# A change to a kernel

A Trainium2 kernel in raw Bass. Each change is traced through the code before it is run; then its result is given, and at the end why.

## The inputs

From the reference program:

~~~python
D_MODEL = 1024
BATCH = 1
SEQ = 512
DEPTH = 1
HEAD_DIM = 64
N_HEADS_NSA = 8
N_KV_NSA = 2
G_NSA = N_HEADS_NSA // N_KV_NSA
N_HEADS_SWA = 8
N_KV_SWA = 2
G_SWA = N_HEADS_SWA // N_KV_SWA
D_NSA = N_HEADS_NSA * HEAD_DIM
D_SWA = N_HEADS_SWA * HEAD_DIM
D_MIX = D_NSA + D_SWA
N_HEADS_TOTAL = N_HEADS_NSA + N_HEADS_SWA
KV_NSA = N_KV_NSA * HEAD_DIM
KV_SWA = N_KV_SWA * HEAD_DIM
N_NSA_BRANCHES = 3
IN_SPLITS = (D_NSA,) + (KV_NSA,) * (2 * N_NSA_BRANCHES) + (N_HEADS_NSA * N_NSA_BRANCHES, D_SWA, KV_SWA, KV_SWA)
N_IN = sum(IN_SPLITS)
CMP_LEN = 32
CMP_STRIDE = 16
CMP_HIDDEN = 256
SEL_LEN = 64
SEL_TOPK = 16
SEL_CHUNK = 64
NSA_WINDOW = 512
SWA_WINDOW = 128
BLOCK_Q = 128
N_EXPERTS = 16
N_GROUPS = 4
EXPERTS_PER_GROUP = N_EXPERTS // N_GROUPS
TOP_K = 2
D_EXPERT = 512
EPS = 1e-6
NEG_INF = -1e30
ATTN_SCALE = HEAD_DIM ** -0.5
kernel_name = 'hybrid_nsa_swa_sink_grouped_moe_adaln'
~~~

The reference program's inputs, by name, type and shape:

~~~text
x: float32 [1, 512, 1024]
c: float32 [1, 1024]
w_router: float32 [1024, 16]
ada_w: float32 [1, 1024, 6144]
ada_b: float32 [1, 6144]
norm1_g: float32 [1, 1024]
norm2_g: float32 [1, 1024]
w_in: float32 [1, 1024, 2072]
w_out: float32 [1, 1024, 1024]
nsa_q_gain: float32 [1, 64]
nsa_k_gain: float32 [1, 3, 64]
cmp_pos_k: float32 [1, 32, 64]
cmp_pos_v: float32 [1, 32, 64]
cmp_w1_k: float32 [1, 2048, 256]
cmp_w2_k: float32 [1, 256, 64]
cmp_w1_v: float32 [1, 2048, 256]
cmp_w2_v: float32 [1, 256, 64]
swa_q_gain: float32 [1, 64]
swa_k_gain: float32 [1, 64]
swa_sinks: float32 [1, 8]
beta_nsa: float32 [1, 512]
beta_swa: float32 [1, 512]
moe_w1: float32 [1, 16, 1024, 512]
moe_w3: float32 [1, 16, 1024, 512]
moe_w2: float32 [1, 16, 512, 1024]
~~~

## The kernel

This version passes the check below. Parts that the changes do not touch are left out, as marked.

~~~python
from contextlib import ExitStack
import concourse.bass as bass
from concourse import mybir
ALU = mybir.AluOpType
ACT = mybir.ActivationFunctionType
AX = mybir.AxisListType
F32 = mybir.dt.float32
BF16 = mybir.dt.bfloat16
I32 = mybir.dt.int32
U32 = mybir.dt.uint32
P = 128
T, D = 512, 1024
TT = T // P
KD = D // P
DH = 64
HN, HS, KV = 8, 8, 2
GQ = HN // KV
AUG = DH + 2
CMP_LEN, CMP_STRIDE, CMP_HID = 32, 16, 256
NC = (T - CMP_LEN) // CMP_STRIDE + 1
SWA_WINDOW = 128
NE, NG, EPG, DE = 16, 4, 4, 512
EPS = 1e-6
NEG = -1e30
C_QN, C_KC, C_VC, C_KSL, C_VSL, C_KW, C_VW, C_GATE, C_QS, C_KS, C_VS = (
# ... lines 26 to 29 left out
MAXB = (2 * T) // P + NE - 1
def decoder_layer(nc, x, c, w_router, ada_w, ada_b, norm1_g, norm2_g, w_in, w_out, nsa_q_gain, nsa_k_gain,
                  cmp_pos_k, cmp_pos_v, cmp_w1_k, cmp_w2_k, cmp_w1_v, cmp_w2_v, swa_q_gain, swa_k_gain,
                  swa_sinks, beta_nsa, beta_swa, moe_w1, moe_w3, moe_w2, out, taps=None):
# ... lines 34 to 36 left out
    with ctx:
        def sb(name, shape, dt=F32):
            return ctx.enter_context(nc.sbuf_tensor(name, shape, dt))
        def sem(name):
            return ctx.enter_context(nc.semaphore(name))
        x_sb = sb("x_sb", [P, TT, D])
        norm_x = sb("norm_x", [P, TT, D])
        featT = sb("featT", [P, KD, T])
        ring = sb("ring", [P, 2, 12288])
# ... lines 46 to 48 left out
        gate2_row = sb("gate2_row", [P, D])
# ... lines 50 to 59 left out
        ident = sb("ident", [P, P])
# ... lines 61 to 65 left out
        mod_col = sb("mod_col", [P, 4 * KD])
# ... lines 67 to 69 left out
        junk = stage[:, 0, 0:D]
        hstat = sb("hstat", [P, TT, N_R])
        hrstd = sb("hrstd", [P, TT, N_R])
        att = stage[:, :, :].rearrange("p b n -> p (b n)")
        def view(at, *shape):
            n = 1
            for d in shape:
                n *= d
            v = att[:, at[0]:at[0] + n]
            at[0] += n
            if len(shape) == 2:
                v = v.rearrange("p (a b) -> p a b", a=shape[0])
            if len(shape) == 3:
                v = v.rearrange("p (a b c) -> p a b c", a=shape[0], b=shape[1])
            return v
        at = [0]
        qhat = view(at, 2, TT, AUG)
        qT = view(at, 2, T)
        probs = view(at, 4, T)
        probsT = view(at, 2, T)
        zT = probs.rearrange("p a b -> p (a b)")[:, 0:2 * T].rearrange("p (a b) -> p a b", a=2)
        kchat = view(at, KV, AUG)
        assert at[0] <= 6144
# ... lines 93 to 106 left out
        squares = norm_x[:, :, :].rearrange("p i (c n) -> p (i c) n", c=2)
        cmpmask = sb("cmpmask", [P, TT, NC])
        causal = sb("causal", [P, P], BF16)
        before = sb("before", [P, P], BF16)
        allmask = sb("allmask", [P, P], BF16)
        tpos = sb("tpos", [P, TT])
        tpos_i = sb("tpos_i", [P, TT], I32)
        cpos = sb("cpos", [P, 1])
        cpos_i = sb("cpos_i", [P, 1], I32)
# ... lines 116 to 119 left out
        sums = sb("sums", [P, 4, 2])
        fac = sb("fac", [P, 4, 2])
        esink = sb("esink", [P, 4, 2])
        kcss = sb("kcss", [P, 4])
        cmp_w1 = ring[:, 0, 0:CMP_LEN * CMP_HID].rearrange("p (l n) -> p l n", l=CMP_LEN)
# ... lines 125 to 132 stand in the diff
        aff, first, second, gate, cand, aff2 = [view(at, TT, NE) for _ in range(6)]
        top1, top2, gscore, gsel, gcand = [view(at, TT, NG) for _ in range(5)]
        orstd = view(at, 2 * TT)
# ... lines 136 to 142 stand in the diff
        S2 = [ctx.enter_context(nc.psum_tensor(f"score{i}", [P, 2, 512], F32)) for i in range(2)]
        banks = [S2[0][:, 0, :], S2[0][:, 1, :], S2[1][:, 0, :], S2[1][:, 1, :]]
        banks += [ctx.enter_context(nc.psum_tensor(f"bank{i}", [P, 512], F32))[:, :] for i in range(4, 8)]
        s_small = sem("s_small")
        s_x = sem("s_x")
# ... lines 148 to 179 left out
        s_out = sem("s_out")
# ... lines 181 to 255 left out
        r_xh = sem("r_xh")
        r_tr = sem("r_tr")
        r_ev_a = sem("r_ev_a")
        r_ev_v = sem("r_ev_v")
        r_lg = sem("r_lg")
        r_lm = sem("r_lm")
# ... lines 262 to 275 stand in the diff
        ada_t = ada_w[0].rearrange("(k p) n -> k p n", p=P)
        win_t = w_in[0].rearrange("(k p) n -> p k n", p=P)
        def REST(eng, body, last=GQ):
            with eng.Fori(1, last) as i:
                body(i, False)
        KSRC = [(C_KSL, R_KSL, 2), (C_KW, R_KW, 3), (C_KS, R_KS, 5)]
        V_COL = {0: C_VSL, 1: C_VW, 2: C_VS}
        def swap_kv(cols, swapped):
            if swapped:
                return cols.rearrange("p (v s d) -> p s v d", v=KV, s=2)
            return cols.rearrange("p (s v d) -> p s v d", v=KV, s=2)
# ... lines 287 to 292 stand in the diff
            sp.dma_start(vrow[0:8, :], c.rearrange("a (r n) -> (a r) n", n=P)).then_inc(s_small, 16)
            sp.dma_start(vrow[8:16, :], norm1_g.rearrange("a (r n) -> (a r) n", n=P)).then_inc(s_small, 16)
            sp.dma_start(vrow[16:24, :], norm2_g.rearrange("a (r n) -> (a r) n", n=P)).then_inc(s_small, 16)
            for b in range(2):
                half = slice(b * GQ * DH, (b + 1) * GQ * DH)
                sp.dma_start(vrow[24:28, b * DH:(b + 1) * DH], beta_nsa[0, half].rearrange("(i d) -> i d", d=DH)).then_inc(s_small, 16)
                sp.dma_start(vrow[28:32, b * DH:(b + 1) * DH], beta_swa[0, half].rearrange("(i d) -> i d", d=DH)).then_inc(s_small, 16)
            sp.dma_start(pos_row[:, 0:DH], cmp_pos_k[0]).then_inc(s_small, 16)
            sp.dma_start(pos_row[:, DH:P], cmp_pos_v[0]).then_inc(s_small, 16)
            def load_ada(n):
                g, k = n // KD, n % KD
                if n >= 3:
                    sp.wait_ge(s_ada_used, n - 2)
                sp.dma_start(stage[:, n % 3, :], ada_t[k, :, g * 2048:(g + 1) * 2048]).then_inc(s_ada_w[n % 3], 16)
            for n in range(3):
                load_ada(n)
            sp.dma_start(x_sb[:], x_t).then_inc(s_x, 16)
            for n in range(3, KD):
                load_ada(n)
            for g, (c0, w) in enumerate(W_GROUPS[:3]):
                sp.dma_start(w_stage[:, g, :, 0:w], win_t[:, :, c0:c0 + w]).then_inc(s_win[g], 16)
            for n in range(KD, 3 * KD):
                load_ada(n)
            sp.wait_ge(s_pj, 5 * TT)
            for n, (w1, w2) in enumerate(((cmp_w1_k, cmp_w2_k), (cmp_w1_v, cmp_w2_v))):
# ... lines 318 to 323 stand in the diff
                    rows = w_out[0, g * 512 + b * 256:g * 512 + (b + 1) * 256, :]
                    sp.dma_start(w_out_sb[b * DH:(b + 1) * DH, 4 * g:4 * g + 4, :], rows.rearrange("(i d) n -> d i n", d=DH)).then_inc(s_wo, 16)
            def load_expert(e, b):
                for m, w in enumerate((moe_w1, moe_w3, moe_w2)):
                    sp.dma_start(exp_w[b][m], w[0, bass.ds(e, 1)].rearrange("a (k p) n -> p (a k) n", p=P)).then_inc(e_w[b], 16)
            sp.wait_ge(w_pv, 16)
# ... lines 330 to 347 stand in the diff
                step.n += 1
                ins.then_inc(s_act, 1)
                act.wait_ge(s_act, step.n)
            step.n = 0
            gains = [nsa_q_gain[0:1], nsa_k_gain[0, 0:1], nsa_k_gain[0, 1:2], nsa_k_gain[0, 2:3], swa_q_gain[0:1], swa_k_gain[0:1]]
            for n, g in enumerate(gains):
                act.dma_start(gain_row[n:n + 1, 0:DH], g).then_inc(s_small, 16)
            act.dma_start(sinks[:], swa_sinks.broadcast_to([P, HS])).then_inc(s_sinks, 16)
# ... lines 356 to 359 left out
            nc.scalar.activation(cond_e[:], vcol[:, 0:8], ACT.Exp, scale=-1.0).then_inc(s_ce, 1)
            act.wait_ge(s_x, 16)
            for i in range(TT):
                nc.scalar.activation(norm_x[:, i, :], x_sb[:, i, :], ACT.Square, accum_out=ssq[:, i:i + 1]).then_inc(s_ssq, 1)
            act.wait_ge(s_modc, 1)
            for k in range(1, KD, 2):
                act.wait_ge(s_tr, k + 1)
                nc.scalar.activation(featT[:, k, :], banks[k % 4][:], ACT.Identity, scale=mod_col[:, k:k + 1],
                                     bias=mod_col[:, 8 + k:9 + k]).then_inc(s_u_a, 1)
            for g, (c0, n) in enumerate(W_GROUPS):
                for i in range(1, TT, 2):
                    act.wait_ge(s_pj, g * TT + i + 1)
                    lo = 0
                    if g == 1:
                        lo = 2 * P
                        nc.scalar.activation(swap_kv(proj[:, i, C_KC:C_KC + lo], True), swap_kv(banks[4 + i][:, 0:lo], False), ACT.Copy)
                    nc.scalar.activation(proj[:, i, c0 + lo:c0 + n], banks[4 + i][:, lo:n], ACT.Copy).then_inc(s_pje_a, 1)
                act.wait_ge(s_pje_v, 2 * (g + 1))
                act.wait_ge(s_pje_a, 2 * (g + 1))
                at0, c1, w1 = [(0, C_QN, 512), (0, C_KSL, 128), (512, C_KW, 128), (2048, C_QS, 512), (1024, C_KS, 128)][g]
                if g == 1:
                    act.wait_ge(s_hred, 1)
                nc.scalar.activation(sqf[:, at0:at0 + TT * w1].rearrange("p (i n) -> p i n", i=TT), proj[:, :, c1:c1 + w1],
# ... lines 383 to 387 left out
            nc.scalar.activation(gates[:], proj[:, :, C_GATE:C_GATE + 3 * HN], ACT.Exp, scale=-1.0).then_inc(s_gexp, 1)
            for n in range(6):
                act.wait_ge(s_kt, n + 1)
                nc.scalar.activation(kT[0:AUG, n, :], banks[n % 2][0:AUG, :], ACT.Copy,
                                     scale=gain_col[:, KSRC[n // 2][2]:KSRC[n // 2][2] + 1]).then_inc(s_kT, 1)
            for n in range(2):
                act.wait_ge(s_zt, n + 1)
                nc.scalar.activation(zT[:, n, :], banks[2 + n][:], ACT.Copy).then_inc(s_zT, 1)
# ... lines 396 to 404 left out
            nc.scalar.activation(kcT[0:AUG, :, :], banks[6][0:AUG, 0:KV * NC].rearrange("p (a n) -> p a n", a=KV), ACT.Copy,
                                 scale=gain_col[:, 1:2]).then_inc(s_kcT, 1)
            def queries_T(i, b, qt, qT_sem, gain):
                act.wait_ge(qt, 2 * i + b + 1)
                nc.scalar.activation(qT[0:AUG, b, :], banks[7][0:AUG, :], ACT.Copy, scale=gain_col[:, gain:gain + 1]).then_inc(qT_sem, 1)
            def out_T(i, chunk, beta, sem):
                nc.scalar.activation(squares[:, bass.ds(i + chunk, 1), :].rearrange("p a n -> p (a n)"), banks[6][:], ACT.Square)
                nc.scalar.activation(featT[:, bass.ds(i + chunk, 1), :].rearrange("p a n -> p (a n)"), banks[6][:], ACT.Copy,
                                     scale=vcol[:, bass.ds(i + beta, 1)]).then_inc(sem, 1)
            def pT_out(g, q, fresh):
# ... lines 415 to 418 left out
                nc.scalar.activation(probsT[:, 1, 0:w], banks[5][:, 0:w], ACT.Copy).then_inc(n_pT_a, 1)
            def nsa(i, first):
                queries_T(i, 0, n_qt, n_qT, 0)
                queries_T(i, 1, n_qt, n_qT, 0)
                for u in range(8):
# ... lines 424 to 433 left out
                    for r in range(2):
                        ins = nc.scalar.activation(probs[:, 2 * b + r, 0:w], S2[b][:, r, 0:w], ACT.Exp,
                                                   bias=nmax[:, b, r:r + 1], accum_out=sums[:, b, r:r + 1])
# ... lines 437 to 441 left out
                    if u in (5, 6):
                        act.wait_ge(n_pct, 2 * i + u - 4)
                        nc.scalar.activation(pcT[0:NC, :], banks[7][0:NC, :], ACT.Copy).then_inc(n_pcT, 1)
# ... lines 445 to 450 left out
            def swa_evac(g, fresh):
# ... lines 452 to 454 left out
                nc.scalar.activation(probsT[:, 1, :], banks[5][:], ACT.Copy).then_inc(w_pT_a, 1)
            def swa(i, first):
                queries_T(i, 0, w_qt, w_qT, 4)
                queries_T(i, 1, w_qt, w_qT, 4)
                for u in range(4):
# ... lines 460 to 462 left out
                    for q in range(2):
                        nc.scalar.activation(probs[:, u, q * 2 * P:(q + 1) * 2 * P], banks[u][:, q * 2 * P:(q + 1) * 2 * P],
                                                   ACT.Exp, bias=nmax[:, u, q:q + 1], accum_out=sums[:, u, q:q + 1])
                    nc.scalar.activation(esink[:, u, :], nmax[:, u, 0:2], ACT.Exp,
                                         bias=sinks[:, bass.ds(i + GQ * (u % 2), 1)]).then_inc(w_p, 1)
# ... lines 468 to 477 left out
            def scaled(j):
# ... lines 479 to 481 left out
                nc.scalar.activation(o_tmp[:, j % 2, :], banks[2 * (j % 2)], ACT.Copy, scale=orstd[:, j // 2:j // 2 + 1]).then_inc(o_a, 1)
            def squares2(i):
                act.wait_ge(o_x, 2 * i + 2)
                nc.scalar.activation(junk2, x_sb[:, i, :], ACT.Square, accum_out=ssq2[:, i:i + 1]).then_inc(r_sq, 1)
                act.wait_ge(r_sq, i + 1)
            def u2_out(i):
                act.wait_ge(r_tr, i + 1)
                for k in range(4):
                    m = nc.scalar.activation(featT[:, 4 + k, i * P:(i + 1) * P], banks[5 + 2 * (i % 2)][:, k * P:(k + 1) * P],
                                             ACT.Identity, scale=mod_col[:, 20 + k:21 + k], bias=mod_col[:, 28 + k:29 + k])
# ... lines 492 to 496 left out
                if j % 2 == 1 and j >= 5:
                    u2_out((j - 5) // 2)
            squares2(3)
            u2_out(2)
# ... lines 501 to 518 stand in the diff
            nc.gpsimd.memset(acc[:, 0, :], 0.0).then_inc(s_acc0, 1)
            nc.gpsimd.memset(acc[:, 1, :], 0.0).then_inc(s_acc0, 1)
            nc.gpsimd.memset(ones[:], 1.0).then_inc(s_gp, 1)
            nc.gpsimd.memset(gain_row[:, DH:AUG], 1.0).then_inc(s_const, 1)
            nc.gpsimd.memset(minus_half[:], -0.5).then_inc(s_gp, 1)
            pool.wait_ge(s_gp, 3)
            nc.gpsimd.affine_select(out=ident[:], in_=ident[:], compare_op=ALU.not_equal, fill=1.0, base=0,
                                    pattern=[[-1, P]], channel_multiplier=1).then_inc(s_const, 1)
            pool.wait_ge(s_const, 2)
            nc.gpsimd.tensor_copy(identb[:], ident[:]).then_inc(s_const, 1)
# ... lines 529 to 534 left out
            nc.gpsimd.iota(tpos_i[:], pattern=[[P, TT]], base=0, channel_multiplier=1)
            nc.gpsimd.iota(cpos_i[:], pattern=[[0, 1]], base=CMP_LEN - 1, channel_multiplier=CMP_STRIDE).then_inc(s_poolc, 1)
            pool.wait_ge(s_poolc, 1)
            nc.gpsimd.affine_select(out=causal[:], in_=causal[:], compare_op=ALU.is_ge, fill=NEG, base=0,
                                    pattern=[[-1, P]], channel_multiplier=1)
            nc.gpsimd.affine_select(out=before[:], in_=before[:], compare_op=ALU.is_gt, fill=NEG, base=0,
                                    pattern=[[1, P]], channel_multiplier=-1)
            nc.gpsimd.affine_select(out=cmpmask[:], in_=cmpmask[:], compare_op=ALU.is_ge, fill=NEG, base=1 - CMP_LEN,
                                    pattern=[[P, TT], [-CMP_STRIDE, NC]], channel_multiplier=1)
            nc.gpsimd.affine_select(out=rowok[:], in_=rowok[:], compare_op=ALU.is_ge, fill=0.0, base=1 - CMP_LEN,
                                    pattern=[[P, TT]], channel_multiplier=1)
# ... lines 546 to 548 left out
            for h in range(HN + HS):
                slope = (slopes_nsa + slopes_swa)[h]
                nc.gpsimd.memset(augq[:, h, :, 0], slope)
                ins = nc.gpsimd.tensor_scalar(augq[:, h, :, 1], tpos[:], -slope, None, ALU.mult)
# ... lines 553 to 562 left out
            pool.wait_ge(s_hms, 1)
            nc.gpsimd.tensor_tensor(hrstd[:].rearrange("p i r -> p (i r)"), hrstd[:].rearrange("p i r -> p (i r)"),
                                    minus_half[:], ALU.pow).then_inc(s_hrs, 1)
            pool.wait_ge(s_kcms, 1)
            nc.gpsimd.tensor_tensor(kcss[0:NC, 0:2], kcss[0:NC, 0:2], minus_half[0:NC, 0:2], ALU.pow).then_inc(s_kcrs, 1)
# ... lines 568 to 578 stand in the diff
                step.n += 1
                ins.then_inc(s_dve, 1)
                dve.wait_ge(s_dve, step.n)
            step.n = 0
            dve.wait_ge(s_small_t, 1)
# ... lines 584 to 587 left out
            step(nc.vector.tensor_scalar(cond_e[:], cond_e[:], 1.0, None, ALU.add))
            step(nc.vector.reciprocal(cond_e[:], cond_e[:]))
            step(nc.vector.tensor_tensor(cond[:], cond_e[:], vcol[:, 0:8], ALU.mult))
            def ada(n):
                g, k = n // KD, n % KD
# ... lines 593 to 600 left out
                nc.vector.scalar_tensor_tensor(out=acc[:, g % 2, :], in0=stage[:, n % 3, :], scalar=cond[:, k:k + 1],
                                               in1=acc[:, g % 2, :], op0=ALU.mult, op1=ALU.add).then_inc(s_ada_used, 1)
# ... lines 603 to 605 left out
            nc.vector.tensor_scalar(rstd[:], ssq[:], 1.0 / D, EPS, ALU.mult, ALU.add).then_inc(s_ms, 1)
            dve.wait_ge(s_rs, 1)
            for i in range(TT):
                nc.vector.tensor_scalar(norm_x[:, i, :], x_sb[:, i, :], rstd[:, i:i + 1], None, ALU.mult).then_inc(s_nx, 1)
            for n in range(4, KD):
                ada(n)
            dve.wait_ge(s_mod, 1)
            nc.vector.scalar_tensor_tensor(out=mod_col[:, 0:8], in0=banks[7][:, 8:16], scalar=1.0, in1=vcol[:, 8:16],
                                           op0=ALU.add, op1=ALU.mult)
            nc.vector.tensor_copy(mod_col[:, 8:16], banks[7][:, 0:8]).then_inc(s_modc, 1)
            dve.wait_ge(s_modc, 1)
            for k in range(0, KD, 2):
                dve.wait_ge(s_tr, k + 1)
                nc.vector.tensor_scalar(featT[:, k, :], banks[k % 4][:], mod_col[:, k:k + 1], mod_col[:, 8 + k:9 + k],
                                        ALU.mult, ALU.add).then_inc(s_u_v, 1)
            n = KD
            for g, (c0, w) in enumerate(W_GROUPS):
                for i in range(0, TT, 2):
                    dve.wait_ge(s_pj, g * TT + i + 1)
                    lo = 0
                    if g == 1:
                        lo = 2 * P
                        nc.vector.tensor_copy(swap_kv(proj[:, i, C_KC:C_KC + lo], True), swap_kv(banks[4 + i][:, 0:lo], False))
                    nc.vector.tensor_copy(proj[:, i, c0 + lo:c0 + w], banks[4 + i][:, lo:w]).then_inc(s_pje_v, 1)
                    if i == 0 and g > 0:
                        dve.wait_ge(s_sq, g)
                        at0, r0, nh = [(0, R_QN, 8), (0, R_KSL, 2), (512, R_KW, 2), (2048, R_QS, 8)][g - 1]
                        nc.vector.tensor_reduce(hstat[:, :, r0:r0 + nh], sq_heads(at0, nh), AX.X, ALU.add).then_inc(s_hred, 1)
                    for _ in range(2):
                        if n < 3 * KD:
                            ada(n)
                            n += 1
                            if n == 2 * KD:
# ... lines 639 to 641 left out
                                nc.vector.tensor_copy(mod_col[:, 24:32], banks[2][:, 0:8]).then_inc(s_modc, 1)
                            if n == 3 * KD:
# ... lines 644 to 646 left out
                                nc.vector.scalar_tensor_tensor(
                                    out=mod_col[:, 16:24], in0=banks[2][:, 0:8], scalar=1.0, in1=vcol[:, 16:24],
                                    op0=ALU.add, op1=ALU.mult).then_inc(s_modc, 1)
            dve.wait_ge(s_sq, 5)
            nc.vector.tensor_reduce(hstat[:, :, R_KS:R_KS + 2], sq_heads(1024, 2), AX.X, ALU.add).then_inc(s_hred, 1)
            dve.wait_ge(s_hred, 5)
            nc.vector.tensor_scalar(hrstd[:], hstat[:], 1.0 / DH, EPS, ALU.mult, ALU.add).then_inc(s_hms, 1)
# ... lines 654 to 661 left out
            g4 = gates[:].rearrange("p i (h b) -> p i h b", b=3)
            step(nc.vector.tensor_tensor(g4[:, :, :, 0], g4[:, :, :, 0], rowok[:].unsqueeze(2).broadcast_to([P, TT, HN]), ALU.mult))
            dve.wait_ge(s_hrs, 1)
            for n in range(6):
# ... lines 666 to 669 left out
                nc.vector.tensor_tensor(khat[:, n % 2, :, 0:DH], proj[:, :, c0 + v * DH:c0 + (v + 1) * DH],
                                        hrstd[:, :, r0 + v:r0 + v + 1].broadcast_to([P, TT, DH]), ALU.mult).then_inc(s_khat, 1)
            dve.wait_ge(s_zT, 2)
            for v in range(KV):
                win = zT[:, v, 0:NC * CMP_STRIDE].rearrange("p (n l) -> p l n", l=CMP_STRIDE)
                win2 = zT[:, v, CMP_STRIDE:CMP_STRIDE + NC * CMP_STRIDE].rearrange("p (n l) -> p l n", l=CMP_STRIDE)
                for half, w in ((0, win), (1, win2)):
                    lo = half * CMP_STRIDE
                    ins = nc.vector.tensor_tensor(blk[:, lo:lo + CMP_STRIDE, v * NC:(v + 1) * NC], w,
# ... lines 679 to 686 left out
            nc.vector.tensor_scalar(kcss[0:NC, 0:2], kcss[0:NC, 0:2], 1.0 / DH, EPS, ALU.mult, ALU.add).then_inc(s_kcms, 1)
# ... lines 688 to 699 left out
            def chain(ins, sem, base):
                chain.n += 1
                ins.then_inc(sem, 1)
                dve.wait_ge(sem, base + chain.n)
# ... lines 704 to 720 left out
            PER_NSA, PER_SWA = 22, 12
            def nsa(i, first):
                chain.n = 0
                base = PER_NSA * i
                for u in range(8):
                    b, q = u % 2, u // 2
                    w = P * (q + 1)
                    if u == 2:
# ... lines 729 to 733 left out
                        nc.vector.tensor_tensor(scm[:].rearrange("p b i n -> p (b i) n"), scm[:].rearrange("p b i n -> p (b i) n"),
                                                cmax[:].rearrange("p b i -> p (b i)").unsqueeze(2).broadcast_to([P, 2 * TT, NC]),
                                                ALU.add).then_inc(n_scx, 1)
                    dve.wait_ge(n_s, 8 * i + u + 1)
                    nc.vector.tensor_reduce(nmax[:, b, 0:2], S2[b][:, :, 0:w], AX.X, ALU.max, negate=True).then_inc(n_m, 1)
# ... lines 739 to 742 left out
                    if u == 4:
# ... lines 744 to 746 left out
                        for c2 in range(2):
                            ins = nc.vector.tensor_tensor(cfac[:, c2, :], cfac[:, c2, :], gate_cols(i, c2, 0, 1).rearrange(
                                "p i a -> p (i a)"), ALU.mult)
                        chain(ins, n_chain, base)
                        nc.vector.tensor_tensor(ecm[:].rearrange("p b i n -> p (b i) n"), ecm[:].rearrange("p b i n -> p (b i) n"),
                                                cfac[:].rearrange("p b i -> p (b i)").unsqueeze(2).broadcast_to([P, 2 * TT, NC]),
                                                ALU.mult).then_inc(n_ew, 1)
# ... lines 754 to 778 left out
            def swa_evac(g, u, fresh):
# ... lines 780 to 782 left out
                lo = P if u < 2 else 0
                nc.vector.tensor_copy(probsT[:, 0, lo:512], banks[4][:, lo:512]).then_inc(w_pT_v, 1)
            def swa(i, first):
                chain.n = 0
                base = PER_SWA * i
                for u in range(4):
# ... lines 789 to 792 left out
                    nc.vector.tensor_scalar(nmax[:, u, 0:2], nmax[:, u, 0:2], sinks[:, bass.ds(i + GQ * b, 1)], -1.0,
                                            ALU.max, ALU.mult).then_inc(w_m, 1)
# ... lines 795 to 811 left out
            for n in range(1, 4):
                nc.vector.tensor_tensor(squares[:, 4, :], squares[:, 4, :], squares[:, 4 + n, :], ALU.add).then_inc(o_sq, 1)
                dve.wait_ge(o_sq, 2 * n - 1)
                nc.vector.tensor_tensor(squares[:, 0, :], squares[:, 0, :], squares[:, n, :], ALU.add).then_inc(o_sq, 1)
                dve.wait_ge(o_sq, 2 * n)
            dve.wait_ge(o_ssq, 1)
            nc.vector.tensor_scalar(orstd, banks[7][:, 0:2 * TT], 1.0 / 512, EPS, ALU.mult, ALU.add).then_inc(o_ms, 1)
            dve.wait_ge(o_rs, 1)
            chain.n = 0
            def residual1(j):
                i, h = j // 2, slice((j % 2) * 512, (j % 2 + 1) * 512)
                dve.wait_ge(o_a, j + 1)
                t = o_tmp[:, j % 2, :]
                chain(nc.vector.scalar_tensor_tensor(out=t, in0=banks[2 * (j % 2) + 1], scalar=orstd[:, TT + i:TT + i + 1], in1=t,
                                                     op0=ALU.mult, op1=ALU.add), r_chain, 0)
                chain(nc.vector.tensor_tensor(t, t, gate1_row[:, h], ALU.mult), r_chain, 0)
                nc.vector.tensor_tensor(x_sb[:, i, h], x_sb[:, i, h], t, ALU.add).then_inc(o_x, 1)
            def norm2(i):
                dve.wait_ge(r_sq, i + 1)
                nc.vector.tensor_scalar(rstd2[:, i:i + 1], ssq2[:, i:i + 1], 1.0 / D, EPS, ALU.mult, ALU.add).then_inc(r_ms, 1)
                dve.wait_ge(r_rs, i + 1)
                dve.wait_ge(o_x, 2 * i + 2)
                nc.vector.tensor_scalar(norm_x[:, i, :], x_sb[:, i, :], rstd2[:, i:i + 1], None, ALU.mult).then_inc(r_xh, 1)
            def u2_out(i):
                dve.wait_ge(r_tr, i + 1)
                for k in range(4):
                    m = nc.vector.tensor_scalar(featT[:, k, i * P:(i + 1) * P], banks[4 + 2 * (i % 2)][:, k * P:(k + 1) * P],
                                                mod_col[:, 16 + k:17 + k], mod_col[:, 24 + k:25 + k], ALU.mult, ALU.add)
# ... lines 840 to 849 left out
            def ch(ins):
                chain(ins, r_chain, 0)
            def g4(v):
                return v.rearrange("p i (g e) -> p (i g) e", e=EPG)
            def flat(v):
                return v.rearrange("p i g -> p (i g)")
            def over(v, n):
                return v.unsqueeze(2).broadcast_to([P, v.shape[1], n])
            dve.wait_ge(r_lg, TT)
            dve.wait_ge(s_desc, 1)
            lg = banks[0][:, 0:TT * NE].rearrange("p (i e) -> p i e", i=TT)
            ch(nc.vector.tensor_reduce(lmax, lg, AX.X, ALU.max, negate=True))
            nc.vector.tensor_tensor(aff, lg, over(lmax, NE), ALU.add).then_inc(r_lm, 1)
            dve.wait_ge(r_ex, 1)
            ch(nc.vector.tensor_reduce(lsum, aff, AX.X, ALU.add))
            ch(nc.vector.reciprocal(lsum, lsum))
            ch(nc.vector.tensor_tensor(aff, aff, over(lsum, NE), ALU.mult))
            def first_max(onehot, scores, best, work, count):
                ch(nc.vector.tensor_reduce(best, scores, AX.X, ALU.max))
                ch(nc.vector.tensor_tensor(work, scores, over(best, EPG), ALU.is_equal))
                ch(nc.vector.tensor_tensor(work, work, descend.unsqueeze(1).broadcast_to([P, count, EPG]), ALU.mult))
                ch(nc.vector.tensor_reduce(flat(cmax4)[:, 0:count], work, AX.X, ALU.max))
                ch(nc.vector.tensor_tensor(onehot, work, over(flat(cmax4)[:, 0:count], EPG), ALU.is_equal))
            first_max(g4(first), g4(aff), flat(top1), g4(cand), TT * NG)
            ch(nc.vector.scalar_tensor_tensor(out=aff2, in0=first, scalar=-4.0, in1=aff, op0=ALU.mult, op1=ALU.add))
# ... lines 875 to 916 stand in the diff
            pe.wait_ge(s_small, N_SMALL)
            nc.tensor.transpose(banks[0][:, 0:32], vrow[0:32, :], ident[0:32, 0:32])
            nc.tensor.transpose(banks[1][0:AUG, 0:6], gain_row[:, :], ident[0:6, 0:6])
            nc.tensor.transpose(banks[2][:, 0:CMP_LEN], pos_row[:, :], ident[0:CMP_LEN, 0:CMP_LEN]).then_inc(s_small_t, 1)
            pe.wait_ge(s_cols, 1)
            pe.wait_ge(s_nx, TT)
            def x_transposes(k):
                if k >= 4:
                    pe.wait_ge(s_u_v if k % 2 == 0 else s_u_a, k // 2 - 1)
                for i in range(TT):
                    m = nc.tensor.transpose(banks[k % 4][:, i * P:(i + 1) * P], norm_x[:, i, k * P:(k + 1) * P], ident[:])
# ... lines 928 to 930 left out
            pe.wait_ge(s_ada_used, KD)
# ... lines 932 to 934 left out
            for k in range(4, KD):
                x_transposes(k)
            pe.wait_ge(s_u_v, KD // 2)
            pe.wait_ge(s_u_a, KD // 2)
            def project(g, i):
# ... lines 940 to 944 left out
                elif i == 3:
                    pe.wait_ge(s_modc, 1)
                for k in range(KD):
                    m = nc.tensor.matmul(banks[4 + i][:, 0:n], featT[:, k, i * P:(i + 1) * P], w_stage[:, g % 3, k, 0:n],
                                         start=(k == 0), stop=(k == KD - 1))
# ... lines 950 to 1144 left out
            def out_project(j):
                i, h = j // 2, slice((j % 2) * 512, (j % 2 + 1) * 512)
                if j >= 2:
                    pe.wait_ge(o_x, j - 1)
                for k in range(KD):
                    m = nc.tensor.matmul(banks[2 * (j % 2) + k // 4], featT[:, k, i * P:(i + 1) * P], w_out_sb[:, k, h],
                                         start=(k % 4 == 0), stop=(k % 4 == 3))
                m.then_inc(o_pj, 1)
            def x_hat_T(i):
                pe.wait_ge(r_xh, i + 1)
# ... lines 1155 to 1159 left out
                for k in range(KD):
                    m = nc.tensor.transpose(banks[4 + 2 * (i % 2) + k // 4][:, (k % 4) * P:(k % 4 + 1) * P], norm_x[:, i, k * P:(k + 1) * P],
                                            ident[:])
                m.then_inc(r_tr, 1)
            def logits(i):
                pe.wait_ge(r_ev_a, i + 1)
                pe.wait_ge(r_ev_v, i + 1)
                for k in range(KD):
                    m = nc.tensor.matmul(banks[0][:, i * NE:(i + 1) * NE], featT[:, k, i * P:(i + 1) * P], wr[:, k, :],
                                         start=(k == 0), stop=(k == KD - 1))
# ... lines 1170 to 1174 left out
            pe.wait_ge(s_wr, 16)
            pe.wait_ge(o_x, 2 * TT)
            logits(0)
            x_hat_T(2)
            logits(1)
# ... lines 1180 to 1212 stand in the diff
def kernel(**inputs):
    import numpy as _np
    import concourse.bacc as _bacc
    from concourse import mybir as _mybir
    from concourse.bass_utils import run_bass_kernel_spmd as _run
    nc = _bacc.Bacc("TRN2", target_bir_lowering=False, num_devices=1)
    arrays, args = {}, []
    for name in _INS:
        a = _np.ascontiguousarray(inputs[name])
        arrays[f"in_{name}"] = a
        args.append(nc.dram_tensor(f"in_{name}", a.shape, _mybir.dt.from_np(a.dtype), kind="ExternalInput").ap())
    args.append(nc.dram_tensor("out_dram", (1, T, D), F32, kind="ExternalOutput").ap())
# ... lines 1225 to 1227 left out
~~~

## The check

Each version is built for the chip and then run in the instruction-level simulator with its race detector on. The run must end, and the outputs must be finite and agree with the reference within bounds. A version can fail by a data race, a semaphore race, a deadlock, NaN or inf, wrong values, a read of memory that it has not written, or a refusal by the build. The simulator fills memory that was never written with NaN and refuses most reads of bytes that still belong to an earlier tile. The race detector takes semaphore waits and drains, with what follows from them, as order. Queue order serves between TensorE's matmuls and transposes, except in the row-tile case below; on another engine it does not order a compute instruction's write after an earlier compute instruction's read, whatever the distance. It also counts as data races, when nothing orders them, two engines on one PSUM bank and 32-partition quadrant, reads included; two matmuls from different row tiles of one tiling mode into one bank and quadrant; and two Pool instructions in which different Q7 cores both read or both write the same 16 partitions, the cores being counted from each operand's start partition. A wait on an engine's compute instruction covers its earlier compute instructions. Most reads of SBUF or PSUM bytes last written under another tensor's name are refused, padding included.

## Change 1, to the kernel above

~~~diff
--- before.py
+++ after.py
@@ -125,8 +125,10 @@
         cmp_w2 = ring[:, 0, 8192:8192 + 4 * DH].rearrange("p (a n) -> p a n", a=4)
         w_out_sb = ring[:, 0, 0:KD * D].rearrange("p (k n) -> p k n", k=KD)
         sqf = norm_x[:, :, :].rearrange("p i n -> p (i n)")
-        hT = att[:, 0:DE * TT].rearrange("p (f n) -> p f n", f=TT)
-        silu = att[:, 2048:3072].rearrange("p (b n) -> p b n", b=2)
+        silu = att[:, 0:DE]
+        hmid = att[:, DE:2 * DE]
+        hT = att[:, 2 * DE:3 * DE].rearrange("p (f n) -> p f n", f=DE // P)
+        gsm = att[:, 2048:2048 + (NE + 1) * NE].rearrange("p (e f) -> p e f", e=NE + 1)
         o_tmp = att[:, 3072:4096].rearrange("p (b n) -> p b n", b=2)
         junk2 = att[:, 4096:5120]
         at = [5120]
@@ -136,7 +138,25 @@
         ssq2, rstd2, lmax, lsum, gmax, wsum = [view(at, TT) for _ in range(6)]
         descend = view(at, EPG)
         cmax4 = view(at, TT, NG)
-        y = norm_x
+        tri16 = view(at, NE + 1, NE)
+        gsf = view(at, NE + 1)
+        nb = view(at, NE)
+        posf = view(at, 2 * TT)
+        wab = view(at, 2 * TT)
+        assert at[0] <= 6144
+        mcount = sb("mcount", [P, TT * NE], BF16)
+        tri_b = sb("tri_b", [P, P], BF16)
+        ones_b = sb("ones_b", [P, P], BF16)
+        zeros_f = sb("zeros_f", [P, 2 * P])
+        idx = sb("idx", [P, 2 * TT], U32)
+        block_start = sb("block_start", [1, NE + 1], I32)
+        blkbuf = featT[:, :, :].rearrange("p k n -> p (k n)")
+        xg = blkbuf[:, 0:D]
+        xgT = blkbuf[:, D:2 * D].rearrange("p (k n) -> p k n", k=KD)
+        y_sb = blkbuf[:, 2 * D:3 * D]
+        yab = ring[:, :, 0:TT * D].rearrange("p b (i n) -> p b i n", i=TT)
+        xs = nc.dram_tensor("expert_rows", ((MAXB + 2) * P, D), F32, kind="Internal").ap()
+        ys = nc.dram_tensor("expert_outputs", (MAXB * P, D), F32, kind="Internal").ap()
         wr = sb("wr", [P, KD, NE])
         exp_w = [[ring[:, b, m * 4096:(m + 1) * 4096].rearrange("p (k n) -> p k n", k=(KD, KD, DE // P)[m]) for m in range(3)]
                  for b in (1, 0)]
@@ -262,14 +282,30 @@
         r_ex = sem("r_ex")
         r_chain = sem("r_chain")
         r_gate = sem("r_gate")
-        e_pj = sem("e_pj")
-        e_si = sem("e_si")
-        e_h = sem("e_h")
-        e_py = sem("e_py")
-        e_ya = sem("e_ya")
         e_w0 = sem("e_w0")
         e_w1 = sem("e_w1")
         o_fin = sem("o_fin")
+        r_cnt = sem("r_cnt")
+        r_rank = sem("r_rank")
+        t_gs = sem("t_gs")
+        t_idx = sem("t_idx")
+        t_const = sem("t_const")
+        t_zero = sem("t_zero")
+        s_rows = sem("s_rows")
+        s_scat = sem("s_scat")
+        s_xg = sem("s_xg")
+        m_h1 = sem("m_h1")
+        m_h3 = sem("m_h3")
+        m_si = sem("m_si")
+        m_h = sem("m_h")
+        m_xt = sem("m_xt")
+        m_xa = sem("m_xa")
+        m_xv = sem("m_xv")
+        m_ht = sem("m_ht")
+        m_hT = sem("m_hT")
+        m_y = sem("m_y")
+        m_ye = sem("m_ye")
+        c_g = sem("c_g")
         e_w = [e_w0, e_w1]
         out_t = out[0].rearrange("(i p) d -> p i d", p=P)
         x_t = x[0].rearrange("(i p) d -> p i d", p=P)
@@ -287,6 +323,11 @@
         def sq_heads(at0, nh):
             return sqf[:, at0:at0 + TT * nh * DH].rearrange("p (i h d) -> p i h d", i=TT, h=nh)
         block = ctx.enter_context(nc.Block())
+        N_ZERO = MAXB + 2
+        def blocks_of(eng, e):
+            lo = eng.value_load(block_start[0:1, bass.ds(e, 1)], min_val=0, max_val=MAXB)
+            hi = eng.value_load(block_start[0:1, bass.ds(e + 1, 1)], min_val=1, max_val=MAXB)
+            return eng.Fori(lo, hi)
         N_SMALL = 16 * (9 + 6)
         @block.sync
         def _(sp):
@@ -318,6 +359,10 @@
                 sp.dma_start(cmp_w1[n * DH:(n + 1) * DH, :, :], w1[0].rearrange("(l d) n -> d l n", d=DH)).then_inc(s_cw, 16)
                 sp.dma_start(cmp_w2[:, 2 * n:2 * n + 2, :], w2[0].rearrange("(b p) n -> p b n", p=P)).then_inc(s_cw, 16)
             sp.dma_start(wr[:], w_router.rearrange("(k p) n -> p k n", p=P)).then_inc(s_wr, 16)
+            sp.wait_ge(t_zero, 1)
+            for g in range(N_ZERO):
+                sp.dma_start(xs[g * P:(g + 1) * P, :].rearrange("p (a n) -> p a n", n=2 * P),
+                             zeros_f[:].unsqueeze(1).broadcast_to([P, D // (2 * P), 2 * P])).then_inc(s_rows, 16)
             sp.wait_ge(s_kcv, 1)
             for g in range(2):
                 for b in range(2):
@@ -330,18 +375,21 @@
             load_expert(0, 0)
             sp.wait_ge(o_pj, 2 * TT)
             load_expert(1, 1)
-            with sp.Fori(1, NE // 2) as n:
+            sp.wait_ge(t_gs, 1)
+            def store_outputs(e):
+                with blocks_of(sp, e) as g:
+                    sp.wait_ge(m_ye, g + 1)
+                    sp.dma_start(ys[bass.ds(g * P, P), :], y_sb).then_inc(s_rows, 16)
+            with sp.Fori(0, NE // 2 - 1) as n:
                 for b in range(2):
-                    sp.wait_ge(e_py, n * 16 + (8 * b - 8))
-                    load_expert(n * 2 + b, b)
-            for i in range(2 * TT):
+                    store_outputs(n * 2 + b)
+                    load_expert(n * 2 + (b + 2), b)
+            for b in range(2):
+                store_outputs(NE - 2 + b)
+            for i in range(TT):
                 sp.wait_ge(o_fin, i + 1)
-                sp.dma_start(out_t[:, i // 2, (i % 2) * 512:(i % 2 + 1) * 512], y[:, i // 2, (i % 2) * 512:(i % 2 + 1) * 512]).then_inc(s_out, 16)
-            sp.wait_ge(s_out, 16 * 2 * TT)
-            if taps:
-                sp.dma_start(taps['t_x2'].rearrange("(i p) n -> p i n", p=P), x_sb[:]).then_inc(s_out, 16)
-                sp.dma_start(taps['t_aff'].rearrange("(i p) n -> p i n", p=P), aff).then_inc(s_out, 16)
-                sp.wait_ge(s_out, 16 * 2 * TT + 32)
+                sp.dma_start(out_t[:, i, :], x_sb[:, i, :]).then_inc(s_out, 16)
+            sp.wait_ge(s_out, 16 * TT)
         @block.scalar
         def _(act):
             def step(ins):
@@ -501,18 +549,30 @@
             u2_out(3)
             act.wait_ge(r_lm, 1)
             nc.scalar.activation(aff, aff, ACT.Exp).then_inc(r_ex, 1)
-            def hidden(e, f, first):
-                act.wait_ge(e_pj, e * 4 + (f + 1))
-                if not (first and f < 2):
-                    act.wait_ge(e_h, e * 4 + (f - 1))
-                nc.scalar.activation(silu[:, f % 2, :], banks[2 * (f % 2)], ACT.Silu).then_inc(e_si, 1)
-            for b in range(2):
-                for f in range(4):
-                    hidden(b, f, b == 0)
-            with act.Fori(1, NE // 2) as n:
-                for b in range(2):
-                    for f in range(4):
-                        hidden(n * 2 + b, f, False)
+            def xg_load(g):
+                act.dma_start(xg, xs[bass.ds(g * P, P), :]).then_inc(s_xg, 16)
+            def xg_T(g):
+                for k in range(4):
+                    m = nc.scalar.activation(xgT[:, 4 + k, :], banks[5][:, k * P:(k + 1) * P], ACT.Identity,
+                                             scale=mod_col[:, 20 + k:21 + k], bias=mod_col[:, 28 + k:29 + k])
+                m.then_inc(m_xa, 1)
+            act.wait_ge(s_scat, 16 * 2 * TT)
+            xg_load(0)
+            act.wait_ge(m_xt, 1)
+            xg_T(0)
+            xg_load(1)
+            def expert(e):
+                with blocks_of(act, e) as g:
+                    act.wait_ge(m_h1, g + 1)
+                    nc.scalar.activation(silu, banks[0], ACT.Silu).then_inc(m_si, 1)
+                    act.wait_ge(m_ht, g + 1)
+                    nc.scalar.activation(hT, banks[6].rearrange("p (f n) -> p f n", f=DE // P), ACT.Copy).then_inc(m_hT, 1)
+                    act.wait_ge(m_xt, g + 2)
+                    xg_T(g + 1)
+                    xg_load(g + 2)
+            act.wait_ge(t_gs, 1)
+            with act.Fori(0, NE) as e:
+                expert(e)
         @block.gpsimd
         def _(pool):
             nc.gpsimd.memset(ident[:], 0.0).then_inc(s_gp, 1)
@@ -568,11 +628,33 @@
             for k in range(EPG):
                 ins = nc.gpsimd.memset(descend[:, k:k + 1], float(EPG - k))
             ins.then_inc(s_desc, 1)
+            nc.gpsimd.memset(zeros_f[:], 0.0).then_inc(t_zero, 1)
+            nc.gpsimd.memset(ones_b[:], 1.0)
+            nc.gpsimd.memset(tri_b[:], 1.0)
+            nc.gpsimd.memset(tri16, 1.0).then_inc(t_const, 1)
+            pool.wait_ge(t_const, 1)
+            nc.gpsimd.affine_select(out=tri_b[:], in_=tri_b[:], compare_op=ALU.is_gt, fill=0.0, base=0,
+                                    pattern=[[1, P]], channel_multiplier=-1)
+            nc.gpsimd.affine_select(out=tri16, in_=tri16, compare_op=ALU.is_gt, fill=0.0, base=0,
+                                    pattern=[[1, NE + 1], [-1, NE]], channel_multiplier=0).then_inc(t_const, 1)
             pool.wait_ge(o_ms, 1)
             nc.gpsimd.tensor_tensor(orstd, orstd, minus_half[:, 0:2 * TT], ALU.pow).then_inc(o_rs, 1)
             for i in range(TT):
                 pool.wait_ge(r_ms, i + 1)
                 nc.gpsimd.tensor_tensor(rstd2[:, i:i + 1], rstd2[:, i:i + 1], minus_half[:, 0:1], ALU.pow).then_inc(r_rs, 1)
+            pool.wait_ge(s_rows, 16 * N_ZERO)
+            pool.wait_ge(t_idx, 1)
+            pool.wait_ge(r_xh, TT)
+            for n in range(2 * TT):
+                pool.indirect_dma_start(out=xs, out_offset=bass.IndirectOffsetOnAxis(ap=idx[:, n:n + 1], axis=0),
+                                        in_=norm_x[:, n % TT, :], in_offset=None).then_inc(s_scat, 16)
+            total = pool.value_load(block_start[0:1, NE:NE + 1], min_val=NE, max_val=MAXB)
+            pool.wait_ge(s_rows, total * 16 + 16 * N_ZERO)
+            for i in range(TT):
+                for b in range(2):
+                    pool.indirect_dma_start(out=yab[:, b, i, :], out_offset=None, in_=ys,
+                                            in_offset=bass.IndirectOffsetOnAxis(ap=idx[:, b * TT + i:b * TT + i + 1], axis=0)
+                                            ).then_inc(c_g, 16)
         @block.vector
         def _(dve):
             def step(ins):
@@ -875,42 +957,58 @@
             first_max(g4(second), g4(aff2), flat(top2), g4(cand), TT * NG)
             ch(nc.vector.tensor_tensor(gscore, top1, top2, ALU.add))
             first_max(gsel, gscore, gmax, gcand, TT)
-            ch(nc.vector.tensor_tensor(gcand, gscore, gsel, ALU.mult))
-            ch(nc.vector.tensor_reduce(wsum, gcand, AX.X, ALU.add))
+            for b, t in enumerate((top1, top2)):
+                ch(nc.vector.tensor_tensor(t, t, gsel, ALU.mult))
+                ch(nc.vector.tensor_reduce(wab[:, b * TT:(b + 1) * TT], t, AX.X, ALU.add))
+            ch(nc.vector.tensor_tensor(wsum, wab[:, 0:TT], wab[:, TT:2 * TT], ALU.add))
             ch(nc.vector.reciprocal(wsum, wsum))
-            ch(nc.vector.tensor_tensor(top1, top1, gsel, ALU.mult))
-            ch(nc.vector.tensor_tensor(top2, top2, gsel, ALU.mult))
-            ch(nc.vector.tensor_tensor(g4(first), g4(first), over(flat(top1), EPG), ALU.mult))
-            ch(nc.vector.tensor_tensor(g4(second), g4(second), over(flat(top2), EPG), ALU.mult))
-            ch(nc.vector.tensor_tensor(gate, first, second, ALU.add))
-            ch(nc.vector.tensor_tensor(gate, gate, over(wsum, NE), ALU.mult))
-            def expert(e, first):
-                for f in range(4):
-                    dve.wait_ge(e_si, e * 4 + (f + 1))
-                    if f == 0 and not first:
-                        dve.wait_ge(e_py, e * 8)
-                    nc.vector.tensor_tensor(hT[:, f, :], silu[:, f % 2, :], banks[2 * (f % 2) + 1], ALU.mult).then_inc(e_h, 1)
-                for j in range(8):
-                    i, h = j // 2, slice((j % 2) * 512, (j % 2 + 1) * 512)
-                    dve.wait_ge(e_py, e * 8 + (j + 1))
-                    b = banks[4 + j % 4]
-                    g = gate[:, i, bass.ds(e, 1)]
-                    if first:
-                        nc.vector.tensor_scalar(y[:, i, h], b, g, None, ALU.mult).then_inc(e_ya, 1)
-                    else:
-                        dve.wait_ge(e_ya, e * 8 + (j - 7))
-                        nc.vector.scalar_tensor_tensor(out=y[:, i, h], in0=b, scalar=g, in1=y[:, i, h], op0=ALU.mult,
-                                                       op1=ALU.add).then_inc(e_ya, 1)
-            expert(0, True)
-            expert(1, False)
-            with dve.Fori(1, NE // 2) as n:
-                for b in range(2):
-                    expert(n * 2 + b, False)
-            for j in range(2 * TT):
-                i, h = j // 2, slice((j % 2) * 512, (j % 2 + 1) * 512)
-                dve.wait_ge(e_ya, 8 * NE - 7 + j)
-                ch(nc.vector.tensor_tensor(y[:, i, h], y[:, i, h], gate2_row[:, h], ALU.mult))
-                nc.vector.tensor_tensor(y[:, i, h], y[:, i, h], x_sb[:, i, h], ALU.add).then_inc(o_fin, 1)
+            for b in range(2):
+                ch(nc.vector.tensor_tensor(wab[:, b * TT:(b + 1) * TT], wab[:, b * TT:(b + 1) * TT], wsum, ALU.mult))
+            ch(nc.vector.tensor_tensor(g4(first), g4(first), over(flat(gsel), EPG), ALU.mult))
+            ch(nc.vector.tensor_tensor(g4(second), g4(second), over(flat(gsel), EPG), ALU.mult))
+            nc.vector.tensor_tensor(mcount[:], flat(first), flat(second), ALU.add).then_inc(r_cnt, 1)
+            dve.wait_ge(r_rank, 1)
+            dve.wait_ge(t_const, 2)
+            tot = banks[1][:, TT * NE:TT * NE + NE]
+            ch(nc.vector.tensor_scalar(nb, tot, float(P), 1.0, ALU.is_gt, ALU.add))
+            for m in (2, 3):
+                ch(nc.vector.scalar_tensor_tensor(out=nb, in0=tot, scalar=float(m * P), in1=nb, op0=ALU.is_gt, op1=ALU.add))
+            ch(nc.vector.tensor_tensor(gsm, tri16, nb.unsqueeze(1).broadcast_to([P, NE + 1, NE]), ALU.mult))
+            ch(nc.vector.tensor_reduce(gsf, gsm, AX.X, ALU.add))
+            nc.vector.tensor_copy(block_start[:], gsf[0:1, :]).then_inc(t_gs, 1)
+            ch(nc.vector.scalar_tensor_tensor(out=aff2, in0=gsf[:, 0:NE].unsqueeze(1).broadcast_to([P, TT, NE]), scalar=float(P),
+                                              in1=banks[1][:, 0:TT * NE].rearrange("p (i e) -> p i e", i=TT), op0=ALU.mult, op1=ALU.add))
+            for b, t in enumerate((first, second)):
+                ch(nc.vector.tensor_tensor(t, t, aff2, ALU.mult))
+                ch(nc.vector.tensor_reduce(posf[:, b * TT:(b + 1) * TT], t, AX.X, ALU.add))
+            nc.vector.tensor_copy(idx[:], posf).then_inc(t_idx, 1)
+            def xg_T(g):
+                dve.wait_ge(m_xt, g + 1)
+                for k in range(4):
+                    m = nc.vector.tensor_scalar(xgT[:, k, :], banks[4][:, k * P:(k + 1) * P], mod_col[:, 16 + k:17 + k],
+                                                mod_col[:, 24 + k:25 + k], ALU.mult, ALU.add)
+                m.then_inc(m_xv, 1)
+            def expert(e):
+                with blocks_of(dve, e) as g:
+                    dve.wait_ge(m_h3, g + 1)
+                    dve.wait_ge(m_si, g + 1)
+                    nc.vector.tensor_tensor(hmid, silu, banks[1], ALU.mult).then_inc(m_h, 1)
+                    xg_T(g + 1)
+                    dve.wait_ge(s_rows, g * 16 + 16 * N_ZERO)
+                    for n in range(2):
+                        dve.wait_ge(m_y, g * 2 + (n + 1))
+                        m = nc.vector.tensor_tensor(y_sb[:, n * 512:(n + 1) * 512], banks[2 + n], gate2_row[:, n * 512:(n + 1) * 512], ALU.mult)
+                    m.then_inc(m_ye, 1)
+            xg_T(0)
+            dve.wait_ge(t_gs, 1)
+            with dve.Fori(0, NE) as e:
+                expert(e)
+            for i in range(TT):
+                dve.wait_ge(c_g, 16 * 2 * TT)
+                ch(nc.vector.scalar_tensor_tensor(out=x_sb[:, i, :], in0=yab[:, 0, i, :], scalar=wab[:, i:i + 1], in1=x_sb[:, i, :],
+                                                  op0=ALU.mult, op1=ALU.add))
+                nc.vector.scalar_tensor_tensor(out=x_sb[:, i, :], in0=yab[:, 1, i, :], scalar=wab[:, TT + i:TT + i + 1],
+                                               in1=x_sb[:, i, :], op0=ALU.mult, op1=ALU.add).then_inc(o_fin, 1)
         @block.tensor
         def _(pe):
             pe.wait_ge(s_const, 3)
@@ -1180,33 +1278,47 @@
             x_hat_T(3)
             logits(2)
             logits(3)
-            def expert(e, b, n, first):
-                pe.wait_ge(e_w[b], 48 if n is None else n * 48 + 48)
+            pe.wait_ge(r_cnt, 1)
+            pe.wait_ge(t_const, 2)
+            for i in range(TT + 1):
+                o = slice(i * NE, (i + 1) * NE)
+                for j in range(i):
+                    m = nc.tensor.matmul(banks[1][:, o], ones_b[:], mcount[:, j * NE:(j + 1) * NE], start=(j == 0),
+                                         stop=(i == TT and j == TT - 1))
+                if i < TT:
+                    m = nc.tensor.matmul(banks[1][:, o], tri_b[:], mcount[:, o], start=(i == 0), stop=True)
+            m.then_inc(r_rank, 1)
+            def xg_T(g):
+                pe.wait_ge(s_xg, g * 16 + 16)
+                for k in range(KD):
+                    m = nc.tensor.transpose(banks[4 + k // 4][:, (k % 4) * P:(k % 4 + 1) * P], xg[:, k * P:(k + 1) * P], ident[:])
+                m.then_inc(m_xt, 1)
+            def expert(e, b):
                 w1, w3, w2 = exp_w[b]
-                for f in range(4):
-                    if not (first and f < 2):
-                        pe.wait_ge(e_h, e * 4 + (f - 1))
-                    elif f == 0:
-                        pe.wait_ge(r_ex, 1)
-                    for m, w in enumerate((w1, w3)):
+                with blocks_of(pe, e) as g:
+                    pe.wait_ge(m_xa, g + 1)
+                    pe.wait_ge(m_xv, g + 1)
+                    for m, (w, done) in enumerate(((w1, m_h1), (w3, m_h3))):
                         for k in range(KD):
-                            mm = nc.tensor.matmul(banks[2 * (f % 2) + m], w[:, k, f * P:(f + 1) * P], featT[:, k, :],
-                                                  start=(k == 0), stop=(k == KD - 1))
-                    mm.then_inc(e_pj, 1)
-                for j in range(8):
-                    i, h = j // 2, slice((j % 2) * 512, (j % 2 + 1) * 512)
-                    if j == 0:
-                        pe.wait_ge(e_h, e * 4 + 4)
-                    if not (first and j < 4):
-                        pe.wait_ge(e_ya, e * 8 + (j - 3))
-                    for f in range(4):
-                        mm = nc.tensor.matmul(banks[4 + j % 4], hT[:, f, i * P:(i + 1) * P], w2[:, f, h], start=(f == 0), stop=(f == 3))
-                    mm.then_inc(e_py, 1)
-            expert(0, 0, None, True)
-            expert(1, 1, None, False)
-            with pe.Fori(1, NE // 2) as n:
+                            mm = nc.tensor.matmul(banks[m], xgT[:, k, :], w[:, k, :], start=(k == 0), stop=(k == KD - 1))
+                        mm.then_inc(done, 1)
+                    xg_T(g + 1)
+                    pe.wait_ge(m_h, g + 1)
+                    for f in range(DE // P):
+                        mm = nc.tensor.transpose(banks[6][:, f * P:(f + 1) * P], hmid[:, f * P:(f + 1) * P], ident[:])
+                    mm.then_inc(m_ht, 1)
+                    pe.wait_ge(m_hT, g + 1)
+                    for n in range(2):
+                        for f in range(DE // P):
+                            mm = nc.tensor.matmul(banks[2 + n], hT[:, f, :], w2[:, f, n * 512:(n + 1) * 512], start=(f == 0),
+                                                  stop=(f == DE // P - 1))
+                        mm.then_inc(m_y, 1)
+            xg_T(0)
+            pe.wait_ge(t_gs, 1)
+            with pe.Fori(0, NE // 2) as n:
                 for b in range(2):
-                    expert(n * 2 + b, b, n, False)
+                    pe.wait_ge(e_w[b], n * 48 + 48)
+                    expert(n * 2 + b, b)
 _INS = ['x', 'c', 'w_router', 'ada_w', 'ada_b', 'norm1_g', 'norm2_g', 'w_in', 'w_out', 'nsa_q_gain', 'nsa_k_gain',
         'cmp_pos_k', 'cmp_pos_v', 'cmp_w1_k', 'cmp_w2_k', 'cmp_w1_v', 'cmp_w2_v', 'swa_q_gain', 'swa_k_gain',
         'swa_sinks', 'beta_nsa', 'beta_swa', 'moe_w1', 'moe_w3', 'moe_w2']
~~~

### Trace

1. The diff, hunk by hunk.
   - Views: `silu`, `hmid`, `hT`, `gsm` in `att`; `tri16`, `gsf`, `nb`, `posf`, `wab` after `cmax4`.
   - New SBUF: `mcount`, `tri_b`, `ones_b`, `zeros_f`, `idx`, `block_start`. `blkbuf` aliases `featT`, `yab` aliases `ring`; `xs` and `ys` are DRAM.
   - Semaphores: five `e_*` go, seventeen arrive. `blocks_of` loops between two loaded bounds.
   - SP: 25 zero DMAs, stores to `ys`, weight loads, row-tile output; taps removed.
   - ACT: load `xg`, half of `xgT`, Silu, `hT`.
   - Pool: constants, scatter, gather.
   - DVE: counts, block starts, indices, other half of `xgT`, `hmid`, `y_sb`, combine.
   - PE: rank matmuls in bank 1, then per block banks 0-6.

2. Space in `att`. From 5120: 6*64=384, 5*16=80, 8, 6*4=24, 4, 16 give 5636. `tri16` 272 gives 5908, `gsf` 5925, `nb` 5941, `posf` 5949, `wab` 5957, below 6144. `gsm` is 2048..2320 and clears `hT` (1024..1536) and `o_tmp` (3072). New SBUF is under 2 KiB; the total cannot be formed because declarations are left out.

3. Does Pool write `tri16` while `stage` is still in use? The attention views end at 528+1024+2048+1024+132 = 4756. Ada slot 2 covers 4096..6143, but Pool has passed `pool.wait_ge(s_kcms, 1)`, which DVE raises after all 24 `ada` calls (20 slots in the projection loop cover the last 16). The write follows the last use.

4. Can SP hang at `sp.wait_ge(t_zero, 1)`? Pool's `zeros_f` memset follows `s_kcms`, which needs the `cmp_w1`/`cmp_w2` loads; SP issued those before this wait. `w_out` and expert loads come after and do not feed `s_kcms` in the printed lines. No cycle.

5. Constants. `tri_b` keeps 1 where j-p>0, so `matmul(tri_b, mcount)` counts earlier partitions only. `tri16[e,f]` is 1 for f<e. `t_const` 1 orders memsets before the selects, and 2 is awaited by PE and DVE.

6. Rank matmuls in bank 1. i=0: `tri_b` with start. i=1: `ones_b` j=0 with start, then `tri_b` adding. i=4: four `ones_b` matmuls, start at j=0, stop at j=3, columns 64..79. The Trainium skill says the first matmul clears the bits of the whole bank but not its data; does that break a group? Each group ends before the next starts, so no sum is lost. The sums are small integers, exact in fp32, from bf16 ones.

7. Block counts. `nb` = 1 + (tot>128) + (tot>256) + (tot>384); an expert holds at most 512 tokens, so this is enough. Seven extras are the most possible, since eight need at least 1025 of 1024 entries. The total is at most 16+7 = 23 = `MAXB`. `xg_load(g+2)` reaches block 24 with g=22; `xs` has 25 blocks, all zeroed. `ys` reaches block 22. `block_start` has 17 entries and e+1 is at most 16.

8. Routing values. `first` and `second` become one-hots times `gsel`. `wab` holds each top score of the chosen group over their sum. `aff2` = 128*start + rank, and multiplying by the one-hot and reducing gives the row. Rows are unique: two experts of one token differ, and ranks within an expert differ. `idx` column b*TT+i equals scatter n, with `norm_x[:, n % TT, :]`. The multiply of `first` after the unchained `mcount` read lies behind `r_rank`, which follows `r_cnt`.

9. `block_start` readers. ACT, DVE, PE and SP wait `t_gs`; Pool waits `t_idx`, a later DVE instruction, which covers it.

10. `featT` reuse. `xg_load(0)` waits `s_scat` 128, which follows `t_idx`, then `r_rank`, then PE's logits in program order. The old reads and writes are finished. Bank 1's `aff2` read comes after `t_gs`; can PE overwrite it early? PE's block 0 waits `m_xa` 1, whose chain passes through `s_scat` and `t_idx`. Closed.

11. Block 0 by hand. Before the loops: load 0 gives `s_xg` 16, PE transposes (`m_xt` 1), ACT and DVE evacuate (`m_xa` 1, `m_xv` 1), ACT loads block 1. PE: w1 into bank 0 (`m_h1` 1), w3 into bank 1 (`m_h3` 1), `xg_T(1)` at `s_xg` 32 (`m_xt` 2). ACT: Silu (`m_si` 1). DVE: `hmid` (`m_h` 1). PE: transposes into bank 6 (`m_ht` 1). ACT: `hT` (`m_hT` 1), `xg_T(1)`, `xg_load(2)`. PE: banks 2 and 3 (`m_y` 1, 2). DVE: `xg_T(1)`, then `s_rows` 400, `y_sb`, `m_ye` 1. SP stores, `s_rows` 416. Nothing waits backwards.

12. A middle block, g=5. `xg` is overwritten only after `m_xt` 7, so the transposes have read it. `xgT` for block 6 is written after `m_xt` 7, and PE, whose matmuls complete in program order, has finished w1/w3 of block 5. Bank 0: PE rewrites it after its wait on `m_h` 6, and DVE's `hmid` waited `m_si`. `silu` is rewritten after `m_h1` 7, which lies behind PE's wait on `m_h` 6, so DVE has read it. `hmid` is rewritten after `m_h3` 7, later than the PE transposes. `hT` is rewritten after `m_ht` 7, later than the w2 matmuls.

13. Banks 2 and 3: PE has no direct wait on `m_ye`. Is DVE's read ordered before the rewrite? PE writes them for block 6 after `m_h` 7, a DVE instruction later than both `y_sb` reads of block 5, and a wait covers earlier ones. Banks 4/5 are rewritten after both evacuations; bank 6 after `m_hT`. No two engines meet on one bank.

14. `y_sb` for block g waits `s_rows` 400+16g; SP issues one store per `m_ye`, so only one store is in flight and the full count means it landed. The zero DMAs are all counted by 400. The scatter waits for them too.

15. Weights. Experts 0 and 1 are loaded first; the SP loop n=0..6 stores expert 2n+b, then loads 2n+b+2, ending at 15; two final stores follow. Each store waits `m_ye`, after the expert's last w2 read. PE waits 48(n+1), last 384. `e_w[b]` has one expert in flight.

16. Tail. The last trip raises an unused `xg_T(total)` and a load of block total+1; both have data. Pool waits 400+16*total before gathering, so PE is done with `ring`, and every gathered `ys` row has been stored. DVE waits `c_g` 128 for eight gathers. Its two `x_sb` updates are separated by `ch`, and `chain.n` is unchanged by the dynamic loops. SP stores each tile after `o_fin`. Same-engine write-after-read on `x_sb` from `norm2` is covered through `r_xh`, PE and `r_rank`.

17. Operands. Pool touches SBUF only; each VectorE instruction has at most one PSUM input; plain DMAs do not cast; indirect DMAs issue from Pool; matmul outputs stay within a bank.

18. Weighing. No ordering, count or value fault is found. What remains is hidden space, registers for nested dynamic loops, and how overlapping indirect scatters into `xs` are recorded, though their rows are distinct. The riskiest access is PE's rewrite of banks 2 and 3, closed by `pe.wait_ge(m_h, g + 1)` behind DVE's earlier reads. The forecast is that the version passes.

Verdict before the run: it passes the check (chance of passing: 82 in 100).

### Result

The version failed with a semaphore race.

~~~text
SemaphoreRace: The program ends on core 0 but no engine of the core is ordered after these semaphore increments. Wait for each on core 0 before the program ends (a plain Pool drain also waits for Pool's own DMAs):
  semaphore $234 s_xg: Activation (I-861) (incremented it to 288)
~~~

## Trying a fix

The message says that nothing is ordered after ACT's increment of `s_xg` to 288. ACT loads blocks 0 and 1 before its expert loops, and each block adds `xg_load(g + 2)`, so it issues total + 2 loads. The count 288 is 18 loads, hence total is 16. The only waiter, PE's `pe.wait_ge(s_xg, g * 16 + 16)`, is last called with g = total and stops at 272. The load of block 17, which `xg_load(g + 2)` adds, may still be writing `xg` at the end. A repair must wait for total * 16 + 32. Pool already holds `total`, so a wait there needs no new loaded value. The other new DMA counts, on `s_rows`, `s_scat`, `c_g`, `e_w` and `s_out`, are awaited in full.

~~~diff
--- before.py
+++ after.py
@@ -651,4 +651,5 @@
             total = pool.value_load(block_start[0:1, NE:NE + 1], min_val=NE, max_val=MAXB)
             pool.wait_ge(s_rows, total * 16 + 16 * N_ZERO)
+            pool.wait_ge(s_xg, total * 16 + 32)
             for i in range(TT):
                 for b in range(2):
~~~

For total = 16 the new wait asks for 288, the full count, so the last load is ordered before the end. No cycle arises: the last load needs only `m_xt` at total + 1 and ACT's earlier work, neither of which needs the gathers. The added risk is a second register expression on Pool. The end-of-program report names only `s_xg`, although wrong values, compared afterwards, could still have been hidden. Chance of passing: 88 in 100.

The patched version passed the check.

The run confirms that the wait on `s_xg` closes the reported race and that the wait on Pool does not deadlock; the patched version was not run on a chip. The patch cures the fault, since it waits for every load of `xg`. It also adds an order that the fault does not call for: the gathers of `yab` now wait for a load that nobody reads. The same wait after Pool's gathers, or on ACT after its expert loop, would leave them free.

## Why change 1 failed

The rule that decides the case is in the check's message: before the program ends, some engine must be ordered after each DMA's completion increment, even where nobody reads what the DMA brings. Before the change there was no `xg` prefetch, and the printed DMAs of ACT into `gain_row` were awaited in full through `pe.wait_ge(s_small, N_SMALL)`.

On a chip the landed bytes would be unused, so this run's output does not depend on them. The Trainium skill (DMA page) wants a DMA semaphore at 0 at first use and says data has landed only at the full count; whether a load still in flight at the end does harm is unclear.

The trace in hindsight. Step 16 went wrong. It noted an unused `xg_T(total)` and a load of block total+1, "both have data", and so checked only that the source rows existed. It never asked who waits for that load's increment.

Steps 11 and 12 ran block 0 and a middle block, but neither compared the final value of `s_xg` with its largest wait. Even with total unknown, that tally leaves one increment over. Step 14 counted the stores on `s_rows`, and step 16 the gathers on `c_g`, but the prefetch was not counted in the same way. Step 18's list of what remained left it out.

Step 1 also miscounts: the diff adds twenty-one semaphores, not seventeen, though that slip does not bear on the fault.

To carry over. When a change adds a DMA, and above all a prefetch that runs ahead of its consumer, compare the semaphore's final value with the largest wait on it: even for a load that nobody reads, some engine must be ordered after its completion before the program ends, by a wait or, for Pool's own DMAs, by a plain Pool drain.
